# A change to a kernel

A Trainium2 kernel in raw Bass. Each change is traced through the code before it is run; then its result is given, and at the end why.

## The inputs

From the reference program:

~~~python
D_MODEL = 1024
BATCH = 1
SEQ = 256
DEPTH = 1
MOBA_HEADS = 8
MOBA_HEAD_DIM = 128
MOBA_WIDTH = MOBA_HEADS * MOBA_HEAD_DIM
MOBA_BLOCK = 256
MOBA_TOPK = 3
MOBA_QUERY_CHUNK = 64
DN_HEADS = 8
DN_KEY_DIM = 128
DN_VALUE_DIM = 128
DN_QK = DN_HEADS * DN_KEY_DIM
DN_V = DN_HEADS * DN_VALUE_DIM
DN_CONV = 4
DN_CHUNK = 64
IN_SIZES = (MOBA_WIDTH, MOBA_WIDTH, MOBA_WIDTH, DN_QK, DN_QK, DN_V, DN_V, DN_HEADS, DN_HEADS, D_MODEL, D_MODEL)
IN_WIDTH = sum(IN_SIZES)
N_EXPERTS = 64
N_GROUPS = 8
TOPK_GROUPS = 4
TOP_K = 8
EXPERT_DIM = 256
SHARED_DIM = 256
ROUTED_SCALE = 2.5
DISPATCH_BLOCK = 128
LN_EPS = 1e-5
RMS_EPS = 1e-6
L2_EPS = 1e-6
DEEPNORM_ALPHA = (2 * DEPTH) ** 0.25
DEEPNORM_BETA = (8 * DEPTH) ** -0.25
kernel_name = "moba_gdn_gated_merge_moe_deepnorm"
_drawn_inputs = setup_inputs
def setup_inputs(seed: int = 0) -> dict:
    key = jax.random.key(seed)
    ks = jax.random.split(key, 24)
    def nrm(k, shape, scale):
        return jax.random.normal(k, shape, jnp.float32) * scale
    dt = jnp.exp(jax.random.uniform(ks[4], (DEPTH, DN_HEADS), jnp.float32, math.log(1e-3), math.log(1e-1)))
    return {
        "x": nrm(ks[0], (BATCH, SEQ, D_MODEL), 1.0),
        "w_in": nrm(ks[1], (DEPTH, D_MODEL, IN_WIDTH), D_MODEL ** -0.5),
        "dn_conv_w": nrm(ks[2], (DEPTH, DN_CONV, 2 * DN_QK + DN_V), DN_CONV ** -0.5),
        "dn_a_log": jnp.log(jax.random.uniform(ks[3], (DEPTH, DN_HEADS), jnp.float32, 1.0, 16.0)),
        "dn_dt_bias": jnp.log(jnp.expm1(dt)),
        "dn_norm_w": 1.0 + nrm(ks[5], (DEPTH, DN_VALUE_DIM), 0.02),
        "w_branch_a": nrm(ks[6], (DEPTH, MOBA_WIDTH, D_MODEL), MOBA_WIDTH ** -0.5),
        "w_branch_b": nrm(ks[7], (DEPTH, DN_V, D_MODEL), DN_V ** -0.5),
        "w_out": nrm(ks[8], (DEPTH, D_MODEL, D_MODEL), D_MODEL ** -0.5 * DEEPNORM_BETA),
        "ln1_g": 1.0 + nrm(ks[9], (DEPTH, D_MODEL), 0.02),
        "ln1_b": nrm(ks[10], (DEPTH, D_MODEL), 0.02),
        "w_router": nrm(ks[11], (DEPTH, D_MODEL, N_EXPERTS), D_MODEL ** -0.5),
        "router_bias": nrm(ks[12], (DEPTH, N_EXPERTS), 0.01),
        "w_gate_e": nrm(ks[13], (DEPTH, N_EXPERTS, D_MODEL, EXPERT_DIM), D_MODEL ** -0.5),
        "w_up_e": nrm(ks[14], (DEPTH, N_EXPERTS, D_MODEL, EXPERT_DIM), D_MODEL ** -0.5),
        "w_down_e": nrm(ks[15], (DEPTH, N_EXPERTS, EXPERT_DIM, D_MODEL), EXPERT_DIM ** -0.5 * DEEPNORM_BETA),
        "w_gate_s": nrm(ks[16], (DEPTH, D_MODEL, SHARED_DIM), D_MODEL ** -0.5),
        "w_up_s": nrm(ks[17], (DEPTH, D_MODEL, SHARED_DIM), D_MODEL ** -0.5),
        "w_down_s": nrm(ks[18], (DEPTH, SHARED_DIM, D_MODEL), SHARED_DIM ** -0.5 * DEEPNORM_BETA),
        "ln2_g": 1.0 + nrm(ks[19], (DEPTH, D_MODEL), 0.02),
        "ln2_b": nrm(ks[20], (DEPTH, D_MODEL), 0.02),
    }
def setup_inputs(seed=0):
    import zlib
    import numpy as np
    out = dict(_drawn_inputs(seed))
    spreads = {}
    factors = {'dn_norm_w': 2.895, 'ln2_g': 2.837, 'ln2_b': 2.949}
    for name, (base, spread) in spreads.items():
        noise = np.random.default_rng([zlib.crc32(name.encode()), seed]).standard_normal(out[name].shape)
        drawn = base * np.exp(spread * noise) if base else spread * noise
        out[name] = __import__('jax').numpy.asarray(drawn.astype(out[name].dtype))
    for name, factor in factors.items():
        out[name] = (out[name] * factor).astype(out[name].dtype)
    return out
~~~

## The kernel

This version passes the check below. Parts that the changes do not touch are left out, as marked.

~~~python
from contextlib import ExitStack
import numpy as np
import concourse.bass as bass
from concourse import mybir
F32 = mybir.dt.float32
F32R = mybir.dt.float32r
I32 = mybir.dt.int32
BF16 = mybir.dt.bfloat16
ALU = mybir.AluOpType
ACT = mybir.ActivationFunctionType
AX = mybir.AxisListType
P = 128
D = 1024
T = 256
TT = T // P
KC = D // P
H = 8
DH = 128
NE = 64
FE = 256
# ... lines 21 to 29 left out
QK_SCALE = DH ** -0.5
# ... lines 31 to 67 left out
        self.engine, self.semaphore = engine, semaphore
        self.count, self.trip = 0, None
    def did(self, instruction):
        instruction.then_inc(self.semaphore, 1)
        self.count += 1
    def settle(self):
        value = self.count
        if self.trip is not None:
            value = self.trip[0] * self.trip[1] + self.count
        self.engine.wait_ge(self.semaphore, value)
    def then(self, instruction):
        self.did(instruction)
        self.settle()
    def enter(self, i, per):
        self.trip, self.start = (i, per), self.count
    def leave(self, trips):
        per = self.trip[1]
        assert self.count - self.start == per, (self.count - self.start, per)
        self.count, self.trip = self.start + trips * per, None
# ... lines 87 to 92 left out
def build(nc, ctx, x, w_in, dn_conv_w, dn_a_log, dn_dt_bias, dn_norm_w, w_branch_a, w_branch_b, w_out, ln1_g, ln1_b,
          w_router, router_bias, w_gate_e, w_up_e, w_down_e, w_gate_s, w_up_s, w_down_s, ln2_g, ln2_b, table, out):
    def sem(name):
        return ctx.enter_context(nc.semaphore(name))
    place = {}
    def at(name, shape, offset, dtype=F32):
        t = nc.alloc_sbuf_tensor_at(name, shape, dtype, offset=offset)
        place[name] = offset + -(-int(np.prod(shape[1:])) * (2 if dtype == BF16 else 4) // 32) * 32
        return t
    SLOT = 2048
    RING = 16512
    MIXW = RING + 12 * SLOT * 4
# ... lines 105 to 116 stand in the diff
    vb = at("vb", [P, TT, H, DH], place["kd0"])
# ... lines 118 to 124 stand in the diff
    v_nat = at("v_nat", [P, TT, DH], place["qkT"])
    score = at("score", [P, 3, P], place["v_nat"])
# ... lines 127 to 136 stand in the diff
    normw = at("normw", [P, 1], place["alog"])
# ... lines 138 to 146 left out
    smx = at("smx", [P, 8], place["nbeg"])
    eps_l2 = at("eps_l2", [P, 1], place["smx"])
    eps_rms = at("eps_rms", [P, 1], place["eps_l2"])
# ... lines 150 to 156 stand in the diff
    assert END <= nc.sbuf_usable_end, (END, nc.sbuf_usable_end)
    L = at("L", [P, TT, H, P], RING + 6 * SLOT * 4)
# ... lines 159 to 173 left out
    def c(name, n=None):
        a = const[:, CONST[name][0]:CONST[name][1]]
        return a if n is None else a.rearrange("p (n c) -> p n c", n=n)
    ident = c("ident")
    bank = [ctx.enter_context(nc.psum_tensor(f"bank{i}", [P, 512], F32)) for i in range(8)]
# ... lines 179 to 185 stand in the diff
    proj_done = sem("proj_done")
    conv_step, act_done = sem("conv_step"), sem("act_done")
    v_turned, vb_done = sem("v_turned"), sem("vb_done")
    sq_done, sumsq_done, norm_act, norm_set = sem("sq_done"), sem("sumsq_done"), sem("norm_act"), sem("norm_set")
    pair_done, pair_set, kd_set = sem("pair_done"), sem("pair_set"), sem("kd_set")
    masked, lm_turned = sem("masked"), sem("lm_turned")
# ... lines 192 to 199 stand in the diff
    rout_in, shared_in, ln2_in = sem("rout_in"), [sem("gate_s_in"), sem("up_s_in"), sem("down_s_in")], sem("ln2_in")
    exp_in = [sem(f"exp_in{n}") for n in range(12)]
    x1_turned, x1T_vec, x1T_act = sem("x1_turned"), sem("x1T_vec"), sem("x1T_act")
    x1hi_set, x1lo_set = sem("x1hi_set"), sem("x1lo_set")
    log_done, logT_set, log_turned, sco_set = sem("log_done"), sem("logT_set"), sem("log_turned"), sem("sco_set")
# ... lines 205 to 213 left out
    wa_v = w_branch_a[0].rearrange("(k p) n -> p k n", p=P)
    wb_v = w_branch_b[0].rearrange("(k p) n -> p k n", p=P)
    wo_v = w_out[0].rearrange("(k p) n -> p k n", p=P)
    PAIRS, BATCH = NE // 2, 4
    x1r = at("x1r", [P, TT, 2, KC, P], place["const"], F32R)
    yr = at("yr", [P, 2, D], place["x1r"], F32R)
# ... lines 220 to 225 stand in the diff
    xg = [xg0, xg1]
    pick = at("pick", [P, TT, BATCH * SLOTS], TEMP, F32R)
# ... lines 228 to 236 left out
    w_gu_s = at("w_gu_s", [P, 2, KC, FE], MIXW)
# ... lines 238 to 251 left out
    wsum = at("wsum", [P, TT], place["top"])
# ... lines 253 to 267 stand in the diff
    PASSES = T // SLOTS
    block = ctx.enter_context(nc.Block())
    @block.sync
    def _(sp):
# ... lines 272 to 274 left out
        sp.dma_start(conv_rows[:], dn_conv_w[0].rearrange("j (c p) -> (j c) p", p=P)).then_inc(early_in, 16)
        sp.dma_start(dtb[:], dn_dt_bias[0:1, :].to_broadcast([P, H])).then_inc(vec_in, 16)
# ... lines 277 to 327 stand in the diff
        with sp.If(sp.value_load(most_i[0:1, 0:1], min_val=0, max_val=T) > SLOTS):
            with sp.Fori(1, PASSES) as q:
# ... lines 330 to 332 left out
        sp.dma_start(out[0].rearrange("(t p) d -> p t d", p=P), x_nat[:]).then_inc(out_sent, 16)
        sp.wait_ge(out_sent, 16)
    @block.tensor
    def _(pe):
# ... lines 337 to 343 stand in the diff
        pe.wait_ge(x_in, 16)
        pe.wait_ge(early_in, 48)
        for b in range(4):
            for n in range(4):
                k, t = 2 * b + n // 2, n % 2
# ... lines 349 to 356 stand in the diff
        pe.wait_ge(ab_set, 1)
# ... lines 358 to 361 left out
        pe.wait_ge(gate_vec, GATE_G)
# ... lines 363 to 385 stand in the diff
                for n in range(3):
# ... lines 387 to 463 left out
        for n in range(4):
            pe.wait_ge(rms_act, n + 1)
# ... lines 466 to 517 stand in the diff
            last.then_inc(x1_turned, 1)
# ... lines 519 to 637 left out
    def _(act):
        A = nc.scalar.activation
        act.sem_inc(act_done, 4)
        act.sem_inc(vb_done, 2)
# ... lines 642 to 654 stand in the diff
        s.then(A(g_e[:, :, 0:H], g_abs[:], ACT.Exp, scale=-1.0))
        act.wait_ge(const_set, 6)
# ... lines 657 to 662 stand in the diff
        for n in range(TT * H):
            act.wait_ge(wide_done, n // 4 + 1)
            A(edist[:, n], bank[n // 4][:, (n % 4) * P:(n % 4 + 1) * P], ACT.Abs,
              bias=ngc[:, n:n + 1]).then_inc(dist_done, 1)
# ... lines 667 to 669 left out
        A(edist[:], edist[:], ACT.Exp, scale=-1.0).then_inc(dist_done, 1)
        nc.scalar.preload_act_table_set("silu_and_others")
        act.wait_ge(gate_vec, GATE_ALL)
        with act.Fori(0, H // 2) as i:
# ... lines 674 to 686 stand in the diff
                    A(vb[:, t, bass.ds(h, 1)].rearrange("p a c -> p (a c)"), bank[6][:, t * P:(t + 1) * P], ACT.Copy,
                      scale=beta[:, t, bass.ds(h, 1)]).then_inc(vb_done, 1)
        nc.scalar.preload_act_table_set("natural_log_exp_and_others")
        act.wait_ge(act_done, 4 + 4 * H)
        with act.Fori(0, H // 2) as i:
# ... lines 692 to 700 left out
            for b in range(2):
                h = i * 2 + b
                act.wait_ge(pair_done, h + 3)
                A(kd0[:, bass.ds(h, 1)].rearrange("p a c -> p (a c)"), bank[4 + b][:, 0:P], ACT.Copy,
                  scale=e_last[:, bass.ds(h, 1)]).then_inc(kd_set, 1)
# ... lines 706 to 727 left out
        def pair(t, n):
            return t[:, 2 * n:2 * n + 2].rearrange("p h t -> p (h t)")
        for n in range(4):
            A(pair(osq, n), pair(oT, n), ACT.Square).then_inc(rms_act, 1)
        for n in range(4):
            act.wait_ge(rms_mm, n + 1)
            A(pair(osq, n), bank[4 + n][:], ACT.Ln, scale=1.0 / DH, bias=eps_rms[:]).then_inc(rms_act, 1)
# ... lines 735 to 769 stand in the diff
            A(moment[:, t, 1:2], moment[:, t, 1:2], ACT.Ln, bias=eps_ln[:]).then_inc(ln_act, 1)
            act.wait_ge(ln_act, 2 * t + 1)
            A(moment[:, t, 1:2], moment[:, t, 1:2], ACT.Exp, scale=-0.5).then_inc(ln_act, 1)
# ... lines 773 to 790 left out
        def expert_pass(q):
# ... lines 792 to 794 left out
            with act.Fori(0, NE // 8) as i:
                for m in range(4):
# ... lines 797 to 808 left out
                    for s in range(2):
                        A(yr[:, 0, s * 512:(s + 1) * 512], bank[1 + s][:], ACT.Copy,
                          scale=wslot[:, b:b + 1]).then_inc(yhi_set, 1)
# ... lines 812 to 816 left out
        for t in range(TT):
            act.wait_ge(ln2_vec, 8 * t + 5)
# ... lines 819 to 839 stand in the diff
        v.tensor_copy(conv_w[:], bank[4][:, 0:96]).then_inc(xT_vec, 1)
        dve.wait_ge(ab_done, 1)
        v.tensor_copy(abT[:], bank[5][0:16, 0:T]).then_inc(ab_set, 1)
# ... lines 843 to 851 left out
        s.then(v.scalar_tensor_tensor(decay_g[:], g_u[:], -1.0, alog[:].unsqueeze(1).to_broadcast(per_head),
                                      ALU.mult, ALU.mult))
        assert s.count == GATE_G
# ... lines 855 to 860 stand in the diff
# ... lines 861 to 863 left out
        assert s.count == GATE_CUM
# ... lines 865 to 870 stand in the diff
                                     c("tri").unsqueeze(1).to_broadcast(wide), ALU.mult, ALU.mult))
# ... lines 872 to 878 stand in the diff
            s.enter(i, 24)
            for b in range(2):
                h = i * 2 + b
                for n, first in enumerate((8, 0, 16)):
                    def tap(j):
                        return conv_w[:, bass.ds(h + (j * 24 + first), 1)]
                    dve.wait_ge(proj_done, h * 4 + (n + 1))
                    dve.wait_ge(act_done, h * 4 + (n + 1))
                    s.then(v.tensor_scalar(acc[:, n], bank[n][:, 0:T], tap(3), None, ALU.mult))
                    for d in range(1, 4):
# ... lines 889 to 894 stand in the diff
# ... lines 895 to 956 left out
        def pair(t, n):
            return t[:, 2 * n:2 * n + 2].rearrange("p h t -> p (h t)")
        for n in range(4):
            dve.wait_ge(rms_act, 9 + n)
            v.tensor_tensor(pair(oT, n), pair(oT, n), pair(osq, n), ALU.mult).then_inc(rms_vec, 1)
        for n in range(4):
# ... lines 963 to 1006 stand in the diff
# ... lines 1007 to 1014 left out
                s.then(v.tensor_scalar(x_nat[:, t], x_nat[:, t], moment[:, t, 0:1], moment[:, t, 1:2],
                                       ALU.subtract, ALU.mult))
# ... lines 1017 to 1023 stand in the diff
# ... lines 1024 to 1145 left out
~~~

## The check

Each version is built for the chip and then run in the instruction-level simulator with its race detector on. The run must end, and the outputs must be finite and agree with the reference within bounds. A version can fail by a data race, a semaphore race, a deadlock, NaN or inf, wrong values, a read of memory that it has not written, or a refusal by the build. The simulator fills memory that was never written with NaN and refuses most reads of bytes that still belong to an earlier tile. The race detector takes semaphore waits and drains, with what follows from them, as order. Queue order serves between TensorE's matmuls and transposes, except in the row-tile case below; on another engine it does not order a compute instruction's write after an earlier compute instruction's read, whatever the distance. It also counts as data races, when nothing orders them, two engines on one PSUM bank and 32-partition quadrant, reads included; two matmuls from different row tiles of one tiling mode into one bank and quadrant; and two Pool instructions in which different Q7 cores both read or both write the same 16 partitions, the cores being counted from each operand's start partition. A wait on an engine's compute instruction covers its earlier compute instructions. Most reads of SBUF or PSUM bytes last written under another tensor's name are refused, padding included.

## Change 1, to the kernel above

~~~diff
--- before.py
+++ after.py
@@ -105,12 +105,16 @@
     REST = MIXW + 32768
     ring = at("ring", [P, 12, SLOT], RING)
     mixw = at("mixw", [P, 2, 4, KC, P], MIXW)
+    xhi = at("xhi", [P, KC, T], RING, F32R)
+    xlo = at("xlo", [P, KC, T], place["xhi"], F32R)
+    whi = at("whi", [P, 4, KC, P], place["xlo"], F32R)
+    wlo = at("wlo", [P, 4, KC, P], place["whi"], F32R)
     x_nat = at("x_nat", [P, TT, D], REST)
     xT = at("xT", [P, KC, T], place["x_nat"])
     const = at("const", [P, NCONST], place["xT"])
     sga = at("sga", [P, KC, T], place["const"])
-    yaT = at("yaT", [P, H, T], place["sga"])
-    szT = at("szT", [P, H, T], place["yaT"])
+    yahi = at("yahi", [P, H, T], place["sga"], F32R)
+    szT = at("szT", [P, H, T], place["yahi"])
     kT1 = at("kT1", [P, H, P], place["szT"])
     qd1 = at("qd1", [P, H, P], place["kT1"])
     kd0 = at("kd0", [P, H, P], place["qd1"])
@@ -118,7 +122,7 @@
     TEMP = place["vb"]
     acc = at("acc", [P, 3, T], TEMP)
     v_act = at("v_act", [P, T], place["acc"])
-    conv_rows = at("conv_rows", [96, P], RING)
+    conv_rows = at("conv_rows", [96, P], place["szT"])
     w_ab = at("w_ab", [P, KC, 16], place["conv_rows"])
     kn = at("kn", [P, 2, 2 * T], TEMP)
     qkT = at("qkT", [P, 2, T], TEMP)
@@ -127,10 +131,17 @@
     prob = at("prob", [P, 3, P], place["score"])
     probT = at("probT", [P, 3, P], place["prob"])
     gtmp = at("gtmp", [P, 2, T], place["probT"])
-    merged = at("merged", [P, 2, T], place["v_nat"])
+    vT = at("vT", [P, T], place["probT"] + T * 4)
+    merged = at("merged", [P, T], TEMP)
+    mhi = at("mhi", [P, 2, T], place["merged"], F32R)
+    mlo = at("mlo", [P, 2, T], place["mhi"], F32R)
+    assert place["mlo"] <= place["probT"]
     SMALL = max(place["v_act"], place["gtmp"])
     conv_w = at("conv_w", [P, 96], SMALL)
     abT = at("abT", [16, T], place["w_ab"])
+    szhi = at("szhi", [P, H, T], place["x_nat"], F32R)
+    szlo = at("szlo", [P, H, T], place["kd0"], F32R)
+    yalo = at("yalo", [P, H, T], RING + 11 * SLOT * 4, F32R)
     ab = at("ab", [P, TT, 16], place["conv_w"])
     dtb = at("dtb", [P, H], place["ab"])
     alog = at("alog", [P, H], place["dtb"])
@@ -150,7 +161,6 @@
     one = at("one", [P, 1], place["eps_rms"])
     eps_ln = at("eps_ln", [P, 1], place["one"])
     ones = at("ones", [P, P], place["eps_ln"])
-    zeros = at("zeros", [P, 512], place["kd0"], BF16)
     stats = at("stats", [P, TT, 2, 6], place["ones"])
     moment = at("moment", [P, TT, 2], place["stats"])
     END = place["moment"]
@@ -179,7 +189,8 @@
     x_in, early_in, vec_in, ln1_in = sem("x_in"), sem("early_in"), sem("vec_in"), sem("ln1_in")
     mix_in = [[sem(f"mix_in{b}{k}") for k in range(4)] for b in range(2)]
     const_set = sem("const_set")
-    x_turned, xT_vec, xT_act = sem("x_turned"), sem("xT_vec"), sem("xT_act")
+    x_turned, xT_vec, xhi_set, xlo_set = sem("x_turned"), sem("xT_vec"), sem("xhi_set"), sem("xlo_set")
+    whi_set, wlo_set = sem("whi_set"), [sem("wlo_even_set"), sem("wlo_odd_set")]
     ab_done, ab_set = sem("ab_done"), sem("ab_set")
     gate_vec, gate_act = sem("gate_vec"), sem("gate_act")
     cum_done, wide_done, dist_done = sem("cum_done"), sem("wide_done"), sem("dist_done")
@@ -192,8 +203,12 @@
     inv_mm, inv_act, inv_vec = sem("inv_mm"), sem("inv_act"), sem("inv_vec")
     scan_mm, scan_act, scan_vec = sem("scan_mm"), sem("scan_act"), sem("scan_vec")
     rms_act, rms_vec, rms_mm = sem("rms_act"), sem("rms_vec"), sem("rms_mm")
-    att_act, att_mm, att_vec = sem("att_act"), sem("att_mm"), sem("att_vec")
-    mer_act, mer_vec = sem("mer_act"), sem("mer_vec")
+    score_done, att_vec = sem("score_done"), sem("att_vec")
+    vT_turned, p_turned, pv_done = sem("vT_turned"), sem("p_turned"), sem("pv_done")
+    qk_set, vT_set, exp_set, ga_set = sem("qk_set"), sem("vT_set"), sem("exp_set"), sem("ga_set")
+    v_set, probT_set, yahi_set, yalo_set = sem("v_set"), sem("probT_set"), sem("yahi_set"), sem("yalo_set")
+    szhi_set, szlo_set = sem("szhi_set"), sem("szlo_set")
+    gb_set, mer_vec, mhi_set, mlo_set = sem("gb_set"), sem("mer_vec"), sem("mhi_set"), sem("mlo_set")
     ln_act, ln_vec = sem("ln_act"), sem("ln_vec")
     out_sent = sem("out_sent")
     load_turn = sem("load_turn")
@@ -220,6 +235,7 @@
     xg0 = at("xg0", [P, 2, KC, P], place["szT"])
     w_rout = at("w_rout", [P, KC, NE], place["qd1"])
     r_bias = at("r_bias", [P, NE], place["w_rout"])
+    zeros = at("zeros", [P, 512], place["r_bias"], BF16)
     pos = at("pos", [P, TT, NE + 2 * BATCH], place["r_bias"])
     wgt = at("wgt", [P, TT, NE + 2 * BATCH], place["pos"])
     xg1 = at("xg1", [P, 2, KC, P], place["kd0"])
@@ -253,15 +269,19 @@
     most = at("most", [P, 1], place["wsum"])
     most_i = at("most_i", [P, 1], SMALL, I32)
     ln1v = at("ln1v", [P, 2, D], place["szT"])
-    def tiles_of(phase, h):
+    def tile_of(phase, h, k):
         def w(name):
             return w_in_v[:, :, bass.ds(COL[name] + h * P, P)]
         if phase == 0:
-            return [w("kb"), w("qb"), w("vb"), w("z")]
+            return w(("kb", "qb", "vb", "z")[k])
         if phase == 1:
-            return [w("qa"), w("ka"), w("va"), w("ga")]
-        return [w("gb"), wb_v[:, :, bass.ds(h * P, P)], wa_v[:, :, bass.ds(h * P, P)],
-                wo_v[:, bass.ds(h, 1), :].rearrange("p a (k c) -> p (a k) c", k=KC)]
+            return w(("qa", "ka", "va", "ga")[k])
+        if k == 0:
+            return w("gb")
+        if k == 1:
+            before = 0 if isinstance(h, int) and h == 0 else h - 1
+            return wo_v[:, bass.ds(before, 1), :].rearrange("p a (k c) -> p (a k) c", k=KC)
+        return (wb_v if k == 2 else wa_v)[:, :, bass.ds(h * P, P)]
     GATE_G, GATE_WIDE, GATE_CUM, GATE_ALL = 5, 6, 11, 14
     DIST_BANKS, SCAN_MM, LN_VEC = 18, 12, 16
     ROUT_SEL, ROUT_MOST = 32, 37
@@ -277,51 +297,58 @@
         sp.dma_start(alog[:], dn_a_log[0:1, :].to_broadcast([P, H])).then_inc(vec_in, 16)
         sp.dma_start(normw[:], dn_norm_w[0].rearrange("(p a) -> p a", a=1)).then_inc(vec_in, 16)
         def load(phase, i, b):
-            for k, src in enumerate(tiles_of(phase, i * 2 + b)):
-                sp.dma_start(mixw[:, b, k], src).then_inc(mix_in[b][k], 16)
+            for k in range(4):
+                sp.dma_start(mixw[:, b, k], tile_of(phase, i * 2 + b, k)).then_inc(mix_in[b][k], 16)
+        def load_freed(phase, i, b):
+            for w in wlo_set:
+                sp.wait_ge(w, i * 4 + (16 * phase + 2 * b - 2))
+            sp.sem_inc(load_turn, 1)
+            load(phase, i, b)
         for b in range(2):
             load(0, 0, b)
-        def load_weights(names, pair, b):
-            for n in names:
-                w = (w_gate_e, w_up_e, w_down_e)[n]
-                for a in range(2):
-                    src = w[0, bass.ds(pair * 2 + a, 1)].rearrange("a (p k) n -> p (a k n)", p=P)
-                    sp.dma_start(ring[:, 6 * b + 3 * a + n], src).then_inc(exp_in[6 * b + 3 * a + n], 16)
+        def load_expert(pair, b, parts):
+            for n in parts:
+                w = (w_gate_e, w_up_e, w_down_e)[n % 3]
+                src = w[0, bass.ds(pair * 2 + n // 3, 1)].rearrange("a (p k) n -> p (a k n)", p=P)
+                sp.dma_start(ring[:, 6 * b + n], src).then_inc(exp_in[6 * b + n], 16)
         for phase in range(3):
-            with sp.Fori(1 if phase == 0 else 0, H // 2) as i:
+            if phase > 0:
                 for b in range(2):
-                    sp.wait_ge(proj_done, (i * 2 + (phase * H + b - 1)) * 4)
-                    sp.sem_inc(load_turn, 1)
-                    load(phase, i, b)
+                    load_freed(phase, 0, b)
+            with sp.Fori(1, H // 2) as i:
+                for b in range(2):
+                    load_freed(phase, i, b)
             if phase == 0:
-                sp.wait_ge(ab_set, 1)
-                sp.wait_ge(xT_vec, 3)
-                sp.wait_ge(gate_vec, 1)
-                load_weights(range(3), 0, 0)
                 sp.wait_ge(scan_mm, SCAN_MM)
                 sp.dma_start(ln1v[:, 0], ln1_g[0:1, :].to_broadcast([P, D])).then_inc(ln1_in, 16)
                 sp.dma_start(ln1v[:, 1], ln1_b[0:1, :].to_broadcast([P, D])).then_inc(ln1_in, 16)
             if phase == 1:
                 sp.wait_ge(rms_vec, 8)
-                load_weights(range(3), 1, 1)
+                load_expert(1, 1, range(5))
                 sp.dma_start(w_rout[:], w_router[0].rearrange("(k p) n -> p k n", p=P)).then_inc(rout_in, 16)
                 sp.dma_start(r_bias[:], router_bias[0:1, :].to_broadcast([P, NE])).then_inc(rout_in, 16)
-        sp.wait_ge(proj_done, 4 * (3 * H - 1))
-        sp.dma_start(w_gu_s[:, 0], w_gate_s[0].rearrange("(k p) n -> p k n", p=P)).then_inc(shared_in[0], 16)
-        sp.dma_start(w_gu_s[:, 1], w_up_s[0].rearrange("(k p) n -> p k n", p=P)).then_inc(shared_in[1], 16)
-        sp.wait_ge(proj_done, 4 * 3 * H)
+        sp.wait_ge(wlo_set[1], 2 * (3 * H - 1))
+        sp.dma_start(mixw[:, 0, 1], tile_of(2, H, 1)).then_inc(mix_in[0][1], 16)
+        sp.wait_ge(wlo_set[0], 2 * 3 * H)
+        sp.wait_ge(wlo_set[1], 2 * 3 * H)
         sp.dma_start(w_d_s[:], w_down_s[0].rearrange("(c p) n -> p c n", p=P)).then_inc(shared_in[2], 16)
         sp.dma_start(ln2v[:, 0], ln2_g[0:1, :].to_broadcast([P, D])).then_inc(ln2_in, 16)
         sp.dma_start(ln2v[:, 1], ln2_b[0:1, :].to_broadcast([P, D])).then_inc(ln2_in, 16)
+        sp.dma_start(w_gu_s[:, 1], w_up_s[0].rearrange("(k p) n -> p k n", p=P)).then_inc(shared_in[1], 16)
+        sp.wait_ge(wlo_set[1], 2 * 3 * H + 1)
+        sp.dma_start(w_gu_s[:, 0], w_gate_s[0].rearrange("(k p) n -> p k n", p=P)).then_inc(shared_in[0], 16)
+        sp.wait_ge(proj_done, 4 * 3 * H + 1)
+        load_expert(0, 0, range(6))
+        load_expert(1, 1, (5,))
         def stream(first_pair, i):
             for b in range(2):
                 j = first_pair + i * 2 + b
                 sp.wait_ge(gu_done, j)
                 sp.sem_inc(load_turn, 1)
-                load_weights((0, 1), i * 2 + b, b)
+                load_expert(i * 2 + b, b, (0, 1, 3, 4))
                 sp.wait_ge(down_done, j - 1)
                 sp.sem_inc(load_turn, 1)
-                load_weights((2,), i * 2 + b, b)
+                load_expert(i * 2 + b, b, (2, 5))
         with sp.Fori(1, PAIRS // 2) as i:
             stream(0, i)
         sp.wait_ge(rout_step, ROUT_MOST)
@@ -337,7 +364,6 @@
         mm, tr = nc.tensor.matmul, nc.tensor.transpose
         pe.sem_inc(v_turned, 1)
         pe.sem_inc(pair_done, 2)
-        pe.sem_inc(att_mm, 3)
         pe.sem_inc(gu_done, 1)
         pe.sem_inc(scat_done, 1)
         pe.sem_inc(inv_mm, 12)
@@ -349,8 +375,7 @@
                 last = tr(bank[b][:, n * P:(n + 1) * P], x_nat[:, t, k * P:(k + 1) * P], ident)
             last.then_inc(x_turned, 1)
         tr(bank[4][:, 0:96], conv_rows[:], ident[0:96, 0:96]).then_inc(x_turned, 1)
-        pe.wait_ge(xT_vec, 2)
-        pe.wait_ge(xT_act, 2)
+        pe.wait_ge(xT_vec, 4)
         for k in range(KC):
             last = mm(bank[5][0:16, 0:T], w_ab[:, k, :], xT[:, k, :], start=(k == 0), stop=(k == KC - 1))
         last.then_inc(ab_done, 1)
@@ -363,23 +388,29 @@
         flat_g = decay_g[:].rearrange("p t h -> p (t h)")
         mm(bank[7][:, 0:16], c("tri"), flat_g, start=True, stop=True)
         mm(bank[7][:, 16:32], ones[:], flat_g, start=True, stop=True).then_inc(cum_done, 1)
+        pe.wait_ge(xhi_set, 4)
+        pe.wait_ge(xT_vec, 5)
         pe.wait_ge(gate_vec, GATE_WIDE)
         for n in range(TT * H):
             last = mm(bank[n // 4][:, (n % 4) * P:(n % 4 + 1) * P], g_wide[:, n], c("tri"), start=True, stop=True)
             if n % 4 == 3:
                 last.then_inc(wide_done, 1)
-        def project(phase, i, b, k, dst, rhs=xT, natural=False):
-            pe.wait_ge(mix_in[b][k], i * 16 + (phase * H // 2 + 1) * 16)
-            for t in range(TT if natural else 1):
-                for kc in range(KC):
-                    if natural:
-                        last = mm(dst[:, t * P:(t + 1) * P], rhs[:, kc, t * P:(t + 1) * P], mixw[:, b, k, kc],
-                                  start=(kc == 0), stop=(kc == KC - 1))
-                    else:
-                        last = mm(dst[:, 0:T], mixw[:, b, k, kc], rhs[:, kc, :],
-                                  start=(kc == 0), stop=(kc == KC - 1))
+        def split_in(phase, i, b, k):
+            pe.wait_ge(wlo_set[k % 2], i * 4 + (16 * phase + 2 * b + k // 2 + 1))
+        def three(dst, left, right, start, stop):
+            hi, lo = 0, 1
+            for n, (l, r) in enumerate(((hi, hi), (hi, lo), (lo, hi))):
+                last = mm(dst, left[l], right[r], start=start and n == 0, stop=stop and n == 2,
+                          skip_group_check=True)
+            return last
+        def project(phase, i, b, k, dst, rhs=(xhi, xlo)):
+            split_in(phase, i, b, k)
+            for kc in range(KC):
+                last = three(dst[:, 0:T], (whi[:, k, kc], wlo[:, k, kc]), (rhs[0][:, kc, :], rhs[1][:, kc, :]),
+                             kc == 0, kc == KC - 1)
             last.then_inc(proj_done, 1)
         pe.wait_ge(dist_done, DIST_BANKS)
+        pe.wait_ge(xlo_set, 4)
         with pe.Fori(0, H // 2) as i:
             for b in range(2):
                 h = i * 2 + b
@@ -466,52 +497,92 @@
             pe.wait_ge(scan_vec, 10 if n >= 2 else 2)
             mm(bank[4 + n][:], ones[:], osq[:, 2 * n:2 * n + 2].rearrange("p a t -> p (a t)"),
                start=True, stop=True).then_inc(rms_mm, 1)
+        def prob_turn(h):
+            pe.wait_ge(att_vec, h * 9 + 7)
+            for n in range(3):
+                last = tr(bank[5][:, n * P:(n + 1) * P], prob[:, n], ident)
+            last.then_inc(p_turned, 1)
+        def prob_value(h):
+            pe.wait_ge(probT_set, h + 1)
+            pe.wait_ge(v_set, h + 1)
+            if not (isinstance(h, int) and h == 0):
+                pe.wait_ge(yalo_set, h)
+            mm(bank[6][:, 0:P], v_nat[:, 0], probT[:, 0], start=True, stop=True)
+            mm(bank[6][:, P:T], v_nat[:, 0], probT[:, 1], start=True, stop=False)
+            mm(bank[6][:, P:T], v_nat[:, 1], probT[:, 2], start=False, stop=True).then_inc(pv_done, 1)
+        def attend(i, b, first=False):
+            h = i * 2 + b
+            if not first:
+                pe.wait_ge(qk_set, h * 2)
+            project(1, i, b, 0, bank[0])
+            if not first:
+                prob_turn(h - 1)
+            project(1, i, b, 1, bank[1])
+            if not first:
+                pe.wait_ge(vT_set, h)
+            project(1, i, b, 2, bank[2])
+            if not first:
+                prob_value(h - 1)
+            pe.wait_ge(qk_set, h * 2 + 2)
+            if not first:
+                pe.wait_ge(att_vec, h * 9 - 8)
+            mm(bank[4][:, 0:P], qkT[:, 0, 0:P], qkT[:, 1, 0:P], start=True, stop=True)
+            mm(bank[4][:, P:3 * P], qkT[:, 0, P:T], qkT[:, 1, :], start=True, stop=True).then_inc(score_done, 1)
+            if not first:
+                pe.wait_ge(ga_set, h)
+            project(1, i, b, 3, bank[3])
+            pe.wait_ge(vT_set, h + 1)
+            for t in range(TT):
+                last = tr(bank[7][:, t * P:(t + 1) * P], vT[:, t * P:(t + 1) * P], ident)
+            last.then_inc(vT_turned, 1)
         pe.wait_ge(scan_vec, 12)
         pe.wait_ge(rms_act, 8)
-        with pe.Fori(0, H // 2) as i:
-            for b in range(2):
-                h = i * 2 + b
-                pe.wait_ge(att_act, h * 8 + 8)
-                project(1, i, b, 0, bank[0])
-                project(1, i, b, 1, bank[1])
-                project(1, i, b, 2, bank[2], natural=True)
-                pe.wait_ge(att_act, h * 8 + 10)
-                pe.wait_ge(att_vec, h * 9 + 1)
-                mm(bank[4][:, 0:P], qkT[:, 0, 0:P], qkT[:, 1, 0:P], start=True, stop=True)
-                mm(bank[4][:, P:3 * P], qkT[:, 0, P:T], qkT[:, 1, :], start=True, stop=True).then_inc(att_mm, 1)
-                project(1, i, b, 3, bank[3])
-                pe.wait_ge(att_vec, h * 9 + 16)
-                for n in range(3):
-                    last = tr(bank[5][:, n * P:(n + 1) * P], prob[:, n], ident)
-                last.then_inc(att_mm, 1)
-                pe.wait_ge(att_act, h * 8 + 15)
-                mm(bank[6][:, 0:P], v_nat[:, 0], probT[:, 0], start=True, stop=True)
-                mm(bank[6][:, P:T], v_nat[:, 0], probT[:, 1], start=True, stop=False)
-                mm(bank[6][:, P:T], v_nat[:, 1], probT[:, 2], start=False, stop=True).then_inc(att_mm, 1)
-        pe.wait_ge(att_act, 8 + 8 * H)
-        pe.wait_ge(rms_vec, 8)
+        attend(0, 0, first=True)
+        attend(0, 1)
+        with pe.Fori(1, H // 2) as i:
+            for b in range(2):
+                attend(i, b)
+        prob_turn(H - 1)
+        prob_value(H - 1)
+        def project_out(b):
+            wide = [w[:, 1].rearrange("p k c -> p (k c)") for w in (whi, wlo)]
+            for t in range(TT):
+                for s in range(2):
+                    last = three(bank[4 + 2 * t + s][:], [m[:, b, t * P:(t + 1) * P] for m in (mhi, mlo)],
+                                 [w[:, s * 512:(s + 1) * 512] for w in wide], False, False)
+            last.then_inc(proj_done, 1)
+        def merge(i, b, first=False):
+            h = i * 2 + b
+            if not first:
+                pe.wait_ge(gb_set, h)
+            project(2, i, b, 0, bank[0])
+            split_in(2, i, b, 1)
+            if first:
+                pe.sem_inc(proj_done, 1)
+            else:
+                pe.wait_ge(mlo_set, h)
+                project_out(1 - b)
+                pe.wait_ge(mer_vec, h * 5)
+            project(2, i, b, 2, bank[1], rhs=(szhi, szlo))
+            project(2, i, b, 3, bank[2], rhs=(yahi, yalo))
+        pe.wait_ge(vT_set, H)
+        pe.wait_ge(yalo_set, H)
+        pe.wait_ge(v_set, H)
+        pe.wait_ge(probT_set, H)
+        pe.wait_ge(szlo_set, 4)
         pe.wait_ge(const_set, 7)
         for n in range(4):
             mm(bank[4 + n][:], zeros[:, 0:P], zeros[:], start=True, stop=False, skip_group_check=True)
-        with pe.Fori(0, H // 2) as i:
-            for b in range(2):
-                h = i * 2 + b
-                pe.wait_ge(mer_act, h + 1)
-                project(2, i, b, 0, bank[0])
-                pe.wait_ge(mer_vec, h * 5 + 3)
-                project(2, i, b, 1, bank[1], rhs=szT)
-                pe.wait_ge(mer_vec, h * 5 + 5)
-                project(2, i, b, 2, bank[2], rhs=yaT)
-                pe.wait_ge(mer_vec, h * 5 + 10)
-                pe.wait_ge(mix_in[b][3], i * 16 + (H + 1) * 16)
-                wide = mixw[:, b, 3].rearrange("p k c -> p (k c)")
-                for t in range(TT):
-                    for s in range(2):
-                        last = mm(bank[4 + 2 * t + s][:], merged[:, b, t * P:(t + 1) * P],
-                                  wide[:, s * 512:(s + 1) * 512], start=False, stop=False, skip_group_check=True)
-                last.then_inc(proj_done, 1)
+        merge(0, 0, first=True)
+        merge(0, 1)
+        with pe.Fori(1, H // 2) as i:
+            for b in range(2):
+                merge(i, b)
+        pe.wait_ge(wlo_set[1], 2 * 3 * H + 1)
+        pe.wait_ge(mlo_set, H)
+        project_out(1)
         for b in range(4):
-            pe.wait_ge(ln_vec, LN_VEC if b == 0 else LN_VEC)
+            pe.wait_ge(ln_vec, LN_VEC)
             for n in range(4):
                 k, t = 2 * b + n // 2, n % 2
                 last = tr(bank[b][:, n * P:(n + 1) * P], x_nat[:, t, k * P:(k + 1) * P], ident)
@@ -642,13 +713,18 @@
         act.sem_inc(norm_act, 4)
         act.sem_inc(kd_set, 2)
         act.sem_inc(inv_act, 8)
-        act.sem_inc(att_act, 8)
-        act.sem_inc(mer_act, 1)
         act.sem_inc(hidT_set, 1)
         nc.scalar.preload_act_table_set("natural_log_exp_and_others")
-        for b in (1, 3):
+        for b in range(4):
             act.wait_ge(x_turned, b + 1)
-            A(xT[:, 2 * b:2 * b + 2].rearrange("p k t -> p (k t)"), bank[b][:], ACT.Copy).then_inc(xT_act, 1)
+            A(xhi[:, 2 * b:2 * b + 2].rearrange("p k t -> p (k t)"), bank[b][:], ACT.Copy).then_inc(xhi_set, 1)
+        def split_first(b, value, k):
+            act.wait_ge(mix_in[b][k], value)
+            A(whi[:, k].rearrange("p k c -> p (k c)"), mixw[:, b, k].rearrange("p k c -> p (k c)"),
+              ACT.Copy).then_inc(whi_set, 1)
+        def split_next(phase, i, b, k):
+            act.wait_ge(proj_done, i * 8 + (4 * (H * phase + b) + k + 1))
+            split_first(1 - b, i * 16 + 16 * (H // 2 * phase + 1 + b), k)
         act.wait_ge(vec_in, 48)
         act.wait_ge(gate_vec, 3)
         s = Steps(act, gate_act)
@@ -657,6 +733,8 @@
         s.did(A(g_e[:, :, 0:H], g_e[:, :, 0:H], ACT.Ln, bias=one[:]))
         s.did(A(alog[:], alog[:], ACT.Exp))
         s.did(A(g_e[:, :, H:16], ab[:, :, H:16], ACT.Exp, scale=-1.0))
+        for k in range(4):
+            split_first(0, 16, k)
         act.wait_ge(gate_vec, GATE_CUM)
         s.did(A(e_last[:], e_last[:], ACT.Exp))
         s.did(A(nbeg[:], gcl[:, 0], ACT.Exp))
@@ -674,13 +752,15 @@
             for b in range(2):
                 h = i * 2 + b
                 for n in range(2):
+                    split_next(0, i, b, n)
                     act.wait_ge(conv_step, h * 12 + (12 + 4 * (n + 1)))
                     A(kq[:, bass.ds(h, 1), n * T:(n + 1) * T].rearrange("p a t -> p (a t)"), acc[:, n],
                       ACT.Silu).then_inc(act_done, 1)
+                split_next(0, i, b, 2)
                 act.wait_ge(conv_step, h * 12 + 24)
                 act.wait_ge(v_turned, h + 1)
                 A(v_act[:], acc[:, 2], ACT.Silu).then_inc(act_done, 1)
-                act.wait_ge(proj_done, h * 4 + 4)
+                split_next(0, i, b, 3)
                 A(szT[:, bass.ds(h, 1)].rearrange("p a t -> p (a t)"), bank[3][:, 0:T], ACT.Silu).then_inc(act_done, 1)
                 act.wait_ge(v_turned, h + 2)
                 for t in range(TT):
@@ -735,35 +815,69 @@
         act.wait_ge(rms_act, 8)
         for n in range(4):
             A(pair(osq, n), pair(osq, n), ACT.Exp, scale=-0.5).then_inc(rms_act, 1)
+        for n in range(4):
+            act.wait_ge(rms_vec, n + 5)
+            A(pair(szhi, n), pair(szT, n), ACT.Copy).then_inc(szhi_set, 1)
+        def prob_out(h):
+            if not (isinstance(h, int) and h == 0):
+                act.wait_ge(pv_done, h)
+            act.wait_ge(p_turned, h + 1)
+            A(probT[:].rearrange("p a c -> p (a c)"), bank[5][:, 0:3 * P], ACT.Copy).then_inc(probT_set, 1)
+        def value_out(h):
+            act.wait_ge(pv_done, h + 1)
+            A(yahi[:, bass.ds(h, 1)].rearrange("p a t -> p (a t)"), bank[6][:, 0:T], ACT.Copy).then_inc(yahi_set, 1)
+        def attend(i, b, first=False):
+            h = i * 2 + b
+            for n in range(2):
+                split_next(1, i, b, n)
+                if n == 0 and not first:
+                    act.wait_ge(score_done, h)
+                A(qkT[:, n], bank[n][:, 0:T], ACT.Copy).then_inc(qk_set, 1)
+            if not first:
+                prob_out(h - 1)
+            split_next(1, i, b, 2)
+            if not first:
+                act.wait_ge(vT_turned, h)
+            A(vT[:], bank[2][:, 0:T], ACT.Copy).then_inc(vT_set, 1)
+            if not first:
+                value_out(h - 1)
+            act.wait_ge(att_vec, h * 9 + 4)
+            A(prob[:, 0], score[:, 0], ACT.Exp, bias=smx[:, 2:3], accum_out=smx[:, 4:5]).then_inc(exp_set, 1)
+            A(prob[:, 1:3].rearrange("p a c -> p (a c)"), score[:, 1:3].rearrange("p a c -> p (a c)"), ACT.Exp,
+              bias=smx[:, 3:4], accum_out=smx[:, 5:6]).then_inc(exp_set, 1)
+            split_next(1, i, b, 3)
+            if not first:
+                act.wait_ge(att_vec, h * 9)
+            A(gtmp[:, 0], bank[3][:, 0:T], ACT.Exp, scale=-1.0).then_inc(ga_set, 1)
+            act.wait_ge(vT_turned, h + 1)
+            A(v_nat[:].rearrange("p t c -> p (t c)"), bank[7][:, 0:T], ACT.Copy).then_inc(v_set, 1)
         nc.scalar.preload_act_table_set("exp_and_others")
-        with act.Fori(0, H // 2) as i:
-            for b in range(2):
-                h = i * 2 + b
-                act.wait_ge(att_mm, h * 3 + 1)
-                for n in range(2):
-                    act.wait_ge(proj_done, h * 4 + (4 * H + 1 + n))
-                    A(qkT[:, n], bank[n][:, 0:T], ACT.Copy).then_inc(att_act, 1)
-                act.wait_ge(att_mm, h * 3 + 3)
-                act.wait_ge(proj_done, h * 4 + (4 * H + 3))
-                A(v_nat[:].rearrange("p t c -> p (t c)"), bank[2][:, 0:T], ACT.Copy).then_inc(att_act, 1)
-                act.wait_ge(att_vec, h * 9 + 13)
-                A(prob[:, 0], score[:, 0], ACT.Exp, bias=smx[:, 2:3], accum_out=smx[:, 4:5]).then_inc(att_act, 1)
-                A(prob[:, 1:3].rearrange("p a c -> p (a c)"), score[:, 1:3].rearrange("p a c -> p (a c)"), ACT.Exp,
-                  bias=smx[:, 3:4], accum_out=smx[:, 5:6]).then_inc(att_act, 1)
-                act.wait_ge(proj_done, h * 4 + (4 * H + 4))
-                act.wait_ge(att_vec, h * 9 + 9)
-                A(gtmp[:, 0], bank[3][:, 0:T], ACT.Exp, scale=-1.0).then_inc(att_act, 1)
-                act.wait_ge(att_mm, h * 3 + 5)
-                A(probT[:].rearrange("p a c -> p (a c)"), bank[5][:, 0:3 * P], ACT.Copy).then_inc(att_act, 1)
-                act.wait_ge(att_mm, h * 3 + 6)
-                A(yaT[:, bass.ds(h, 1)].rearrange("p a t -> p (a t)"), bank[6][:, 0:T], ACT.Copy).then_inc(att_act, 1)
-        act.wait_ge(att_vec, 9 + 9 * H)
-        with act.Fori(0, H // 2) as i:
-            for b in range(2):
-                h = i * 2 + b
-                act.wait_ge(proj_done, h * 4 + (8 * H + 1))
-                act.wait_ge(mer_vec, h * 5 + 3)
-                A(gtmp[:, 0], bank[0][:, 0:T], ACT.Exp, scale=-1.0).then_inc(mer_act, 1)
+        attend(0, 0, first=True)
+        attend(0, 1)
+        with act.Fori(1, H // 2) as i:
+            for b in range(2):
+                attend(i, b)
+        prob_out(H - 1)
+        value_out(H - 1)
+        def merge(i, b, tiles=range(4)):
+            h = i * 2 + b
+            act.wait_ge(proj_done, i * 8 + (4 * (2 * H + b) + 1))
+            if isinstance(h, int) and h == 0:
+                act.wait_ge(att_vec, 9 * H)
+            else:
+                act.wait_ge(mer_vec, h * 5 - 2)
+            A(gtmp[:, 0], bank[0][:, 0:T], ACT.Exp, scale=-1.0).then_inc(gb_set, 1)
+            for k in tiles:
+                split_next(2, i, b, k)
+            act.wait_ge(mer_vec, h * 5 + 5)
+            A(mhi[:, b], merged[:], ACT.Copy).then_inc(mhi_set, 1)
+        for b in range(2):
+            merge(0, b)
+        with act.Fori(1, H // 2 - 1) as i:
+            for b in range(2):
+                merge(i, b)
+        merge(H // 2 - 1, 0)
+        merge(H // 2 - 1, 1, tiles=(1,))
         nc.scalar.preload_act_table_set("natural_log_exp_and_others")
         for t in range(TT):
             act.wait_ge(ln_vec, 8 * t + 5)
@@ -819,21 +933,30 @@
             A(moment[:, t, 1:2], moment[:, t, 1:2], ACT.Ln, bias=eps_ln[:]).then_inc(ln2_act, 1)
             act.wait_ge(ln2_act, 2 * t + 1)
             A(moment[:, t, 1:2], moment[:, t, 1:2], ACT.Exp, scale=-0.5).then_inc(ln2_act, 1)
+    @block.gpsimd
+    def _(pool):
+        def split_second(b, value, k):
+            pool.wait_ge(whi_set, value)
+            nc.gpsimd.tensor_tensor(wlo[:, k], mixw[:, b, k], whi[:, k].bitcast(F32), ALU.subtract).then_inc(
+                wlo_set[1], 1)
+        with pool.Fori(0, 3 * H // 2) as i:
+            for b in range(2):
+                for k in (1, 3):
+                    split_second(b, i * 8 + (4 * b + k + 1), k)
+        split_second(0, 4 * 3 * H + 1, 1)
     @block.vector
     def _(dve):
         v = nc.vector
         dve.sem_inc(conv_step, 12)
         dve.sem_inc(norm_set, 2)
         dve.sem_inc(pair_set, 12)
-        dve.sem_inc(att_vec, 9)
-        dve.sem_inc(mer_vec, 5)
         dve.sem_inc(hid_set, 1)
         dve.sem_inc(ylo_set, 2)
         dve.sem_inc(drop_set, 2)
         for t, value in ((ones[:], 1.0), (one[:], 1.0), (eps_l2[:], L2_EPS), (eps_rms[:], RMS_EPS),
                          (eps_ln[:], LN_EPS), (smx[:], 0.0)):
             v.memset(t, value).then_inc(const_set, 1)
-        for b in (0, 2):
+        for b in range(4):
             dve.wait_ge(x_turned, b + 1)
             v.tensor_copy(xT[:, 2 * b:2 * b + 2].rearrange("p k t -> p (k t)"), bank[b][:]).then_inc(xT_vec, 1)
         dve.wait_ge(x_turned, 5)
@@ -855,6 +978,11 @@
         s.did(v.tensor_copy(g_wide[:], decay_g[:].rearrange("p t h -> p (t h)").unsqueeze(2).to_broadcast(
             [P, TT * H, P])))
         assert s.count == GATE_WIDE
+        for b in range(4):
+            dve.wait_ge(xhi_set, b + 1)
+            dve.wait_ge(xT_vec, b + 1)
+            part = slice(2 * b, 2 * b + 2)
+            v.tensor_tensor(xlo[:, part], xT[:, part], xhi[:, part].bitcast(F32), ALU.subtract).then_inc(xlo_set, 1)
         s.then(v.tensor_scalar(beta[:], g_e[:, :, H:16], 1.0, None, ALU.add))
         s.then(v.reciprocal(beta[:], beta[:]))
         dve.wait_ge(cum_done, 1)
@@ -865,6 +993,13 @@
         dve.wait_ge(gate_act, 6)
         s.did(v.scalar_tensor_tensor(nbeg[:], nbeg[:], -1.0, beta[:].rearrange("p t h -> p (t h)"),
                                      ALU.mult, ALU.mult))
+        def split_second(b, value, k):
+            dve.wait_ge(whi_set, value)
+            v.tensor_tensor(wlo[:, k], mixw[:, b, k], whi[:, k].bitcast(F32), ALU.subtract).then_inc(wlo_set[0], 1)
+        def split_next(phase, i, b, k):
+            split_second(1 - b, i * 8 + (4 * (H * phase + b + 1) + k + 1), k)
+        for k in (0, 2):
+            split_second(0, k + 1, k)
         dve.wait_ge(dist_done, 19)
         wide = [P, TT * H, P]
         s.did(v.scalar_tensor_tensor(AT[:].rearrange("p t h c -> p (t h) c"), edist[:], QK_SCALE,
@@ -872,7 +1007,7 @@
         s.did(v.tensor_tensor(L[:].rearrange("p t h c -> p (t h) c"), edist[:],
                               c("strict").unsqueeze(1).to_broadcast(wide), ALU.mult))
         assert s.count == GATE_ALL
-        dve.wait_ge(xT_vec, 3)
+        dve.wait_ge(xT_vec, 5)
         s = Steps(dve, conv_step)
         s.count = 12
         with dve.Fori(0, H // 2) as i:
@@ -889,6 +1024,8 @@
                         f = s.then if d < 3 else s.did
                         f(v.scalar_tensor_tensor(acc[:, n, d:T], bank[n][:, 0:T - d], tap(3 - d), acc[:, n, d:T],
                                                  ALU.mult, ALU.add))
+                    if n != 1:
+                        split_next(0, i, b, n)
             s.leave(H // 2)
         def row(t, h):
             return t[:, bass.ds(h, 1)].rearrange("p a c -> p (a c)")
@@ -963,44 +1100,71 @@
             dve.wait_ge(rms_vec, n + 1)
             v.scalar_tensor_tensor(pair(szT, n), pair(oT, n), normw[:], pair(szT, n), ALU.mult,
                                    ALU.mult).then_inc(rms_vec, 1)
+        for n in range(4):
+            dve.wait_ge(szhi_set, n + 1)
+            v.tensor_tensor(pair(szlo, n), pair(szT, n), pair(szhi, n).bitcast(F32), ALU.subtract).then_inc(szlo_set, 1)
         s = Steps(dve, att_vec)
-        s.count = 9
-        with dve.Fori(0, H // 2) as i:
-            s.enter(i, 18)
-            for b in range(2):
-                h = i * 2 + b
-                dve.wait_ge(att_mm, h * 3 + 4)
-                dve.wait_ge(att_act, h * 8 + 5)
-                s.then(v.scalar_tensor_tensor(score[:].rearrange("p a c -> p (a c)"), bank[4][:, 0:3 * P], QK_SCALE,
-                                              c("causal"), ALU.mult, ALU.add))
-                s.did(v.tensor_reduce(smx[:, 0:1], score[:, 0], AX.X, ALU.max))
-                s.then(v.tensor_reduce(smx[:, 1:2], score[:, 1:3].rearrange("p a c -> p (a c)"), AX.X, ALU.max))
-                s.did(v.tensor_scalar(smx[:, 2:4], smx[:, 0:2], -1.0, None, ALU.mult))
-                dve.wait_ge(att_act, h * 8 + 13)
-                s.then(v.reciprocal(smx[:, 6:8], smx[:, 4:6]))
-                s.did(v.tensor_scalar(prob[:, 0], prob[:, 0], smx[:, 6:7], None, ALU.mult))
-                flat = prob[:, 1:3].rearrange("p a c -> p (a c)")
-                s.did(v.tensor_scalar(flat, flat, smx[:, 7:8], None, ALU.mult))
-                dve.wait_ge(att_act, h * 8 + 14)
-                s.then(v.tensor_scalar(gtmp[:, 0], gtmp[:, 0], 1.0, None, ALU.add))
-                s.did(v.reciprocal(row(sga, h), gtmp[:, 0]))
-            s.leave(H // 2)
+        def value_low(h):
+            dve.wait_ge(yahi_set, h + 1)
+            v.tensor_tensor(row(yalo, h), bank[6][:, 0:T], row(yahi, h).bitcast(F32), ALU.subtract).then_inc(
+                yalo_set, 1)
+        def attend(i, b, first=False):
+            h = i * 2 + b
+            split_next(1, i, b, 0)
+            if not first:
+                value_low(h - 1)
+            dve.wait_ge(score_done, h + 1)
+            s.then(v.scalar_tensor_tensor(score[:].rearrange("p a c -> p (a c)"), bank[4][:, 0:3 * P], QK_SCALE,
+                                          c("causal"), ALU.mult, ALU.add))
+            s.did(v.tensor_reduce(smx[:, 0:1], score[:, 0], AX.X, ALU.max))
+            s.then(v.tensor_reduce(smx[:, 1:2], score[:, 1:3].rearrange("p a c -> p (a c)"), AX.X, ALU.max))
+            s.did(v.tensor_scalar(smx[:, 2:4], smx[:, 0:2], -1.0, None, ALU.mult))
+            split_next(1, i, b, 2)
+            dve.wait_ge(exp_set, h * 2 + 2)
+            s.then(v.reciprocal(smx[:, 6:8], smx[:, 4:6]))
+            s.did(v.tensor_scalar(prob[:, 0], prob[:, 0], smx[:, 6:7], None, ALU.mult))
+            flat = prob[:, 1:3].rearrange("p a c -> p (a c)")
+            s.did(v.tensor_scalar(flat, flat, smx[:, 7:8], None, ALU.mult))
+            dve.wait_ge(ga_set, h + 1)
+            s.then(v.tensor_scalar(gtmp[:, 0], gtmp[:, 0], 1.0, None, ALU.add))
+            s.did(v.reciprocal(row(sga, h), gtmp[:, 0]))
+        attend(0, 0, first=True)
+        attend(0, 1)
+        with dve.Fori(1, H // 2) as i:
+            s.enter(i - 1, 18)
+            for b in range(2):
+                attend(i, b)
+            s.leave(H // 2 - 1)
+        value_low(H - 1)
+        s.settle()
         s2 = Steps(dve, mer_vec)
-        s2.count = 5
-        s.settle()
-        with dve.Fori(0, H // 2) as i:
-            s2.enter(i, 10)
-            for b in range(2):
-                h = i * 2 + b
-                dve.wait_ge(mer_act, h + 2)
-                s2.then(v.tensor_scalar(gtmp[:, 0], gtmp[:, 0], 1.0, None, ALU.add))
-                s2.then(v.reciprocal(gtmp[:, 0], gtmp[:, 0]))
-                dve.wait_ge(proj_done, h * 4 + (8 * H + 2))
-                s2.did(v.tensor_tensor(gtmp[:, 1], bank[1][:, 0:T], gtmp[:, 0], ALU.mult))
-                dve.wait_ge(proj_done, h * 4 + (8 * H + 3))
-                s2.then(v.tensor_tensor(merged[:, b], bank[2][:, 0:T], row(sga, h), ALU.mult))
-                s2.did(v.tensor_tensor(merged[:, b], merged[:, b], gtmp[:, 1], ALU.add))
-            s2.leave(H // 2)
+        def merge(i, b, last=False):
+            h = i * 2 + b
+            dve.wait_ge(gb_set, h + 1)
+            s2.then(v.tensor_scalar(gtmp[:, 0], gtmp[:, 0], 1.0, None, ALU.add))
+            s2.then(v.reciprocal(gtmp[:, 0], gtmp[:, 0]))
+            if not last:
+                split_next(2, i, b, 0)
+            dve.wait_ge(proj_done, i * 8 + (4 * (2 * H + b) + 3))
+            s2.did(v.tensor_tensor(gtmp[:, 1], bank[1][:, 0:T], gtmp[:, 0], ALU.mult))
+            if not last:
+                split_next(2, i, b, 2)
+            dve.wait_ge(proj_done, i * 8 + (4 * (2 * H + b) + 4))
+            if not (isinstance(h, int) and h == 0):
+                dve.wait_ge(mlo_set, h)
+            s2.then(v.tensor_tensor(merged[:], bank[2][:, 0:T], row(sga, h), ALU.mult))
+            s2.did(v.tensor_tensor(merged[:], merged[:], gtmp[:, 1], ALU.add))
+            dve.wait_ge(mhi_set, h + 1)
+            v.tensor_tensor(mlo[:, b], merged[:], mhi[:, b].bitcast(F32), ALU.subtract).then_inc(mlo_set, 1)
+        for b in range(2):
+            merge(0, b)
+        with dve.Fori(1, H // 2 - 1) as i:
+            s2.enter(i - 1, 10)
+            for b in range(2):
+                merge(i, b)
+            s2.leave(H // 2 - 2)
+        merge(H // 2 - 1, 0)
+        merge(H // 2 - 1, 1, last=True)
         def layer_norm(done, act_sem, gb):
             s = Steps(dve, done)
             for t in range(TT):
@@ -1017,7 +1181,7 @@
                 s.then(v.tensor_tensor(x_nat[:, t], x_nat[:, t], gb[:, 0], ALU.mult))
                 s.then(v.tensor_tensor(x_nat[:, t], x_nat[:, t], gb[:, 1], ALU.add))
             assert s.count == LN_VEC
-        dve.wait_ge(proj_done, 12 * H)
+        dve.wait_ge(proj_done, 12 * H + 1)
         dve.wait_ge(ln1_in, 32)
         layer_norm(ln_vec, ln_act, ln1v)
         for b in (0, 2):
~~~

### Trace

1. The diff in order.
 - SBUF names: `xhi`, `xlo`, `whi` and `wlo` over the start of `RING`. `yaT` becomes `yahi`. `conv_rows` moves to `place["szT"]`. `vT`, `merged`, `mhi` and `mlo` sit near `TEMP`. `szhi`, `szlo` and `yalo` are new, and `zeros` moves to `place["r_bias"]`.
 - Semaphores: `xhi_set`, `xlo_set`, `whi_set`, two `wlo_set`, and one semaphore per kind of event in place of `att_act`, `att_mm` and `mer_act`.
 - `tile_of` puts `wo` one head late, at k = 1.
 - SP: `load_freed` waits on `wlo_set`. Expert loads move after the projections.
 - PE: `three` split matmuls, plus pipelined `attend` and `merge`.
 - ACT: all four x banks go to `xhi`, then `split_first` and `split_next`.
 - Pool: `wlo` for k = 1, 3.
 - DVE: all four x banks go to `xT`, then `xlo`, `wlo` for k = 0, 2, `szlo`, `yalo` and `mlo`.

2. Layout at `RING` = 16512. `xhi` is 16512..24704, `xlo` ..32896, `whi` ..49280 and `wlo` ..65664. `L` starts at 16512 + 49152 = 65664, so it is not touched. `yalo` starts at 16512 + 90112 = 106624 and ends at 114816 = `MIXW`, which is exactly slot 11. SP loads `range(5)` with b = 1 (slots 6 to 10) during attention and slot 11 only after `proj_done` 4·3·H + 1. This closes.

3. Layout at `TEMP`, as offsets. `qkT` is 0..2048, `v_nat` ..3072, `score` ..4608, `prob` ..6144, `probT` ..7680 and `gtmp` ..9728. `vT` starts at 7680 + 1024 = 8704, which is `gtmp[:, 1]`. Attention uses only `gtmp[:, 0]`, and merge writes `gtmp[:, 1]` after `proj_done` from a PE instruction later than the `vT` transposes. `merged`, `mhi` and `mlo` occupy 0..5120, so the assert holds.

4. `conv_rows` (512 B), `w_ab` (512 B) and `abT` (1024 B) now lie in `kT1` (4096 B). They are read in the opening transposes and matmuls. The writer of `kT1` is left out, so nothing is claimed from it. The `zeros` memset is also left out; its range, 2304..3328 of `kd0`'s 4096 bytes, fits.

5. The opening x copies. PE fills `bank[b]` with four transposes and `last.then_inc(x_turned, 1)`. The old code divided the banks: ACT took `for b in (1, 3)` and DVE took `for b in (0, 2)`. Now ACT runs `for b in range(4)`: `act.wait_ge(x_turned, b + 1)`, then `A(xhi[...], bank[b][:], ACT.Copy)`. DVE runs `for b in range(4)`: `dve.wait_ge(x_turned, b + 1)`, then `v.tensor_copy(xT[...], bank[b][:])`. Does anything order the two reads of one bank?
 - b = 0: both wait for `x_turned` ≥ 1 and nothing else. Before this ACT has only `sem_inc` lines and a table preload, and DVE has only increments and memsets into SBUF.
 - b = 3: both wait for `x_turned` ≥ 4. ACT has waited on no DVE semaphore by then, and DVE has waited on no ACT one.
 - `dve.wait_ge(xhi_set, b + 1)` stands before the `xlo` subtraction, after all the `xT` copies. It orders `xlo` after `xhi`, not the `xT` copy against the `xhi` copy.
 Both copies cover all 128 partitions and all 2 KiB of the same bank. The Trainium skill's PSUM page says that ScalarE and VectorE reading one bank and quadrant at once raise `PSUM_COLLISION`, reads against reads included, and that colliding readers mostly get wrong data. The check counts the pair as a data race. This stays open as a fault, on every bank from 0 to 3.

6. Other double reads of a bank. `yalo` reads `bank[6]` after `dve.wait_ge(yahi_set, h + 1)`, which follows ACT's read of it. The next `bank[6]` matmul waits `yalo_set`. That place is ordered; the opening copies have no such line.

7. The PE refill of banks 0 to 3 in the wide products waits `xhi_set` 4 and `xT_vec` 5, so both readers are done. The split counts: ACT makes 4 + 4·23 + 1 = 97 `whi_set` increments, and Pool's last wait is 4·24 + 1 = 97. `load_freed` at phase 1, i = 0, b = 0 waits 14 = 2·7, which is heads 0 to 6 finished. These close.

8. Lookahead at the end of phase 0. At i = 3, b = 1, `split_next(0, i, b, 0)` waits `mix_in[0][0]` ≥ 48 + 32 = 80, which is five loads. Four are phase 0's: one in the prologue and three in the `Fori`. The fifth is `load_freed(1, 0, 0)`. SP reaches it only after `sp.wait_ge(scan_mm, SCAN_MM)`, with 12, which closes the phase 0 pass. Can `scan_mm` reach 12 without ACT? ACT stands in its queue before head 7's SiLU, and the later ACT work (norms, `kd0`) is behind that. No `pe.sem_inc(scan_mm, ...)` is among PE's opening increments. The scan's own lines are left out, but it consumes pair results such as `kd0`, which ACT writes after this loop. ACT waits for SP, SP for PE, and PE for ACT. This is a second fault, a hang, much later in the run than step 5.

9. Phase 2 opening. `project(2, 0, 0, 0, bank[0])` attaches an increment to its last matmul, and `pe.sem_inc(proj_done, 1)` follows after a wait on `wlo_set[1]`. ACT waits `proj_done` ≥ 65 for `bank[0]`. The PSUM page says that a sequencer increment can fire while the matmul is in flight, so the 65th count could be the bare increment. How the simulator treats `sem_inc` is not shown. This is a possible semaphore race, behind the hang of step 8.

10. Operands. `xhi`, `whi` and `mhi` are written as F32R by ACT and read through `bitcast(F32)` under the same name. Pool's subtraction touches SBUF only. No legality fault shows.

11. Weighing. Step 5 is met first, within the first instructions that touch PSUM, and it rests only on printed lines: two engines read banks 0 to 3 with one shared wait and no order between them. Step 8 is a near-certain hang at the last head of phase 0, and step 9 is a possible race after it. The forecast is a data race reported on the x banks between the ACT and DVE copies. The chief alternative is that the hang is what gets reported.

Verdict before the run: it fails with a data race (chance of passing: 3 in 100).

### Result

The version failed with a data race.

~~~text
PsumBankConflict: PSUM bank conflict (core 0): Activation READ(bank0) and the earlier DVE READ(bank0) both use PSUM bank 0, partitions 0-31, and nothing orders them: the earlier instruction is DVE instruction #7 and engine Activation is only synchronized with DVE instructions through #0.
Prior Instruction I-4158 : DVE TensorCopy wait:S[x_turned]>=1 out=[dt.float32@xT_56_set:[[2048, 128], [1, 512]]] in=[dt.float32@bank0_set:[[512, 128], [1, 512]]]  update:S[xT_vec]++1
Current Instruction I-3060 : ACT Activation wait:S[x_turned]>=1 out=[dt.float32r@xhi_51_set:[[2048, 128], [1, 512]]] in=[dt.float32@bank0_set:[[512, 128], [1, 512]], 0, 1, 0] func=ActivationFunctionType.Copy  update:S[xhi_set]++1
~~~

## Trying a fix

Step 5: ACT I-3060 (`xhi`) and DVE I-4158 (`xT`) both read `bank0` after only `x_turned` ≥ 1. One read must wait for the other, on banks 0 to 3. Steps 8 and 9 name two later faults, mended here too.

~~~diff
--- before.py
+++ after.py
@@ -313,5 +313,5 @@
                 sp.dma_start(ring[:, 6 * b + n], src).then_inc(exp_in[6 * b + n], 16)
         for phase in range(3):
-            if phase > 0:
+            if phase > 1:
                 for b in range(2):
                     load_freed(phase, 0, b)
@@ -320,4 +320,6 @@
                     load_freed(phase, i, b)
             if phase == 0:
+                for b in range(2):
+                    load_freed(1, 0, b)
                 sp.wait_ge(scan_mm, SCAN_MM)
                 sp.dma_start(ln1v[:, 0], ln1_g[0:1, :].to_broadcast([P, D])).then_inc(ln1_in, 16)
@@ -559,4 +561,5 @@
             split_in(2, i, b, 1)
             if first:
+                pe.wait_ge(proj_done, 8 * H + 1)
                 pe.sem_inc(proj_done, 1)
             else:
@@ -718,4 +721,5 @@
         for b in range(4):
             act.wait_ge(x_turned, b + 1)
+            act.wait_ge(xT_vec, b + 1)
             A(xhi[:, 2 * b:2 * b + 2].rearrange("p k t -> p (k t)"), bank[b][:], ACT.Copy).then_inc(xhi_set, 1)
         def split_first(b, value, k):
~~~

ACT reads each x bank after DVE's copy, and DVE's copies wait for no ACT work, so no cycle forms. The first phase 1 loads need `wlo_set` 14 and 16, reached by head 6, and bring `mix_in[0]` to the 80 that head 7 awaits before SP stands on `scan_mm`. The bare increment follows count 65. Totals stay 97. The main risk is a further fault in left-out lines, such as the scan or the `zeros` memset. Chance of passing: 73 in 100.

The patched version passed the check.

The run confirms that the four hunks pass together; the patched version was not run on a chip. The patch cures the read conflict and gives up the overlap of the two copies of a bank; `act.wait_ge(x_turned, b + 1)` is now redundant. Neither the two `load_freed` hunks nor the `proj_done` hunk was tested apart from the `xT_vec` hunk. The text before the patch says "two later faults"; step 9 calls its own only "a possible race", and step 8 rests partly on left-out scan lines.

## Why change 1 failed

The deciding rule stands in the message and in the Trainium skill's page on PSUM: two engines on one bank and quadrant must be ordered, reads included. Before the change ACT copied banks 1 and 3 and DVE banks 0 and 2, so no bank had two readers in these opening copies.

A chip would be harmed too: the PSUM page reports `PSUM_COLLISION` and mostly wrong data for ScalarE and VectorE reads that overlap.

The trace in hindsight. The forecast was right, and step 5 decided it. The message confirms bank 0; banks 1 to 3 follow from the same loops but were not reported. One line of step 1 is too broad: it moves the expert loads after the projections, but `load_expert(1, 1, range(5))` still stands in phase 1, as step 2 says.

Step 8's hang was not run. It rests on the printed waits (80 means five loads, the fifth behind `scan_mm`) and on the scan's own lines, which are left out. The patched version does not have that order: both first phase 1 `load_freed` calls now precede the `scan_mm` wait. Step 9's early count was not run either, and its effect in the simulator is open. The patched version removes it, since PE waits for `proj_done` 65 before the bare increment. Step 4 left the `kT1` writer open, because those lines are left out.

To carry over. When a change lets a second engine access a PSUM bank, for instance to make a rounded copy, check that the two engines' accesses to each bank and quadrant are ordered, reads included; waiting on the same PE increment does not order them.
